# A change to a kernel

A Trainium2 kernel in raw Bass. Each change is traced through the code before it is run; then its result is given, and at the end why.

## The inputs

From the reference program:

~~~python
D_MODEL = 2048
BATCH = 1
SEQ = 512
DEPTH = 1
DEC_BATCH = 8
DEC_SEQ = 1
PAST_LEN = 256
PAGE_SIZE = 128
HEAD_DIM = 64
N_HEADS = 16
D_ATTN = N_HEADS * HEAD_DIM
D_CONV = D_MODEL - D_ATTN
CONV_W = 3
DIL_STEPS = 128
DILATIONS = (1, 4, 16)
WINDOWS = tuple(DIL_STEPS * d for d in DILATIONS)
W_MAX = max(WINDOWS)
N_BUCKETS = 32
MAX_EXACT = N_BUCKETS // 2
MAX_DIST = W_MAX
D_FF = ((8 * D_MODEL + 2) // 3 + 255) // 256 * 256
D_PLE = 256
EPS = 1e-6
SPLITS = [D_ATTN, 2 * D_ATTN, 3 * D_ATTN, 3 * D_ATTN + D_CONV, 3 * D_ATTN + 2 * D_CONV]
D_IN = 3 * D_ATTN + 3 * D_CONV
kernel_name = "hymba_dilated_swa_shortconv_step"
_drawn_inputs = setup_inputs
def setup_inputs(seed: int = 0) -> dict:
    key = jax.random.key(seed)
    ks = jax.random.split(key, 24)
    f32 = jnp.float32
    nrm = lambda k, shape, s=1.0: jax.random.normal(k, shape, f32) * s
    gain = lambda k, shape: 1.0 + 0.05 * jax.random.normal(k, shape, f32)
    L_buf = min(W_MAX, PAST_LEN)
    return {
        "x_prompt": nrm(ks[0], (BATCH, SEQ, D_MODEL)),
        "x_sample": nrm(ks[1], (DEC_BATCH, DEC_SEQ, D_MODEL)),
        "p_prompt": nrm(ks[2], (DEPTH, BATCH, SEQ, D_PLE)),
        "p_sample": nrm(ks[3], (DEPTH, DEC_BATCH, DEC_SEQ, D_PLE)),
        "cache_k": nrm(ks[4], (DEPTH, DEC_BATCH, L_buf, N_HEADS, HEAD_DIM)),
        "cache_v": nrm(ks[5], (DEPTH, DEC_BATCH, L_buf, N_HEADS, HEAD_DIM)),
        "state_conv": nrm(ks[6], (DEPTH, DEC_BATCH, CONV_W - 1, D_CONV)),
        "rel_bias": nrm(ks[7], (N_BUCKETS, N_HEADS), 0.5),
        "g_mix": gain(ks[8], (DEPTH, D_MODEL)),
        "w_in": nrm(ks[9], (DEPTH, D_MODEL, D_IN), D_MODEL ** -0.5),
        "q_norm": gain(ks[10], (DEPTH, HEAD_DIM)),
        "k_norm": gain(ks[11], (DEPTH, HEAD_DIM)),
        "conv_w": nrm(ks[12], (DEPTH, CONV_W, D_CONV), CONV_W ** -0.5),
        "g_attn_out": gain(ks[13], (DEPTH, D_ATTN)),
        "g_conv_out": gain(ks[14], (DEPTH, D_CONV)),
        "w_out": nrm(ks[15], (DEPTH, D_ATTN + D_CONV, D_MODEL), (D_ATTN + D_CONV) ** -0.5),
        "g_ffn": gain(ks[16], (DEPTH, D_MODEL)),
        "w_gate": nrm(ks[17], (DEPTH, D_MODEL, D_FF), D_MODEL ** -0.5),
        "w_up": nrm(ks[18], (DEPTH, D_MODEL, D_FF), D_MODEL ** -0.5),
        "w_down": nrm(ks[19], (DEPTH, D_FF, D_MODEL), D_FF ** -0.5),
        "g_ple": gain(ks[20], (DEPTH, D_MODEL)),
        "w_ple_gate": nrm(ks[21], (DEPTH, D_MODEL, D_MODEL), D_MODEL ** -0.5),
        "w_ple_proj": nrm(ks[22], (DEPTH, D_PLE, D_MODEL), D_PLE ** -0.5),
    }
def setup_inputs(seed=0):
    import zlib
    import numpy as np
    out = dict(_drawn_inputs(seed))
    spreads = {}
    factors = {'g_ple': 21.502}
    for name, (base, spread) in spreads.items():
        noise = np.random.default_rng([zlib.crc32(name.encode()), seed]).standard_normal(out[name].shape)
        drawn = base * np.exp(spread * noise) if base else spread * noise
        out[name] = __import__('jax').numpy.asarray(drawn.astype(out[name].dtype))
    for name, factor in factors.items():
        out[name] = (out[name] * factor).astype(out[name].dtype)
    return out
~~~

## The kernel

This version passes the check below. Parts that the changes do not touch are left out, as marked.

~~~python
from contextlib import ExitStack
import numpy as np
import concourse.bass as bass
from concourse import mybir
F32 = mybir.dt.float32
F32R = mybir.dt.float32r
ALU = mybir.AluOpType
ACT = mybir.ActivationFunctionType
X = mybir.AxisListType.X
P = 128
D_MODEL, SEQ, DEC, PAST = 2048, 512, 8, 256
HEADS, HD = 16, 64
# ... lines 13 to 19 left out
T = SEQ + DEC
HALF = T // 2
KT = D_MODEL // P
KA = D_ATTN // P
KC = D_CONV // P
QB = SEQ // P
KU = 8
UNIT = KU * P
RAW, HILO = 2, 4
KP2 = KT // 2
EARLY = KP2 // 2
FT = D_FF // P
PAIRS = FT
TURN = 4
DOWN = ((4,), (7, 7), (8, 7), (6, 5))
CHUNKS = len(DOWN)
KCACHE = PAST // P
# ... lines 37 to 40 left out
KINDS = (V_, K_, Q_, H_, C_, B_)
PAIR_UNITS = 2 * len(KINDS)
U_CONV = KA * PAIR_UNITS
U_ATTN = U_CONV + KT
U_G = U_ATTN + KT
G_UNITS = 7 * PAIRS
U_D = U_G + G_UNITS
# ... lines 48 to 52 left out
T_CONV = KA * len(KINDS)
T_ATTN = T_CONV + KT
T_D = T_ATTN + KT
# ... lines 56 to 61 left out
SQ_X = 0
SQ_CONV = SQ_X + 2 * (KC + KA - 1)
SQ_ATTN = SQ_X + 2 * (KC + KA)
SQ_FFN = SQ_ATTN
SQ_PLE = SQ_FFN + 2 * KT
N_X, N_CONV, N_ATTN, N_FFN, N_PLE = range(1, 6)
CONSTANTS = 13
# ... lines 69 to 75 stand in the diff
def bucket_table():
    dist = SEQ - 1 - np.arange(BIAS_W)
    n = np.maximum(dist, 1)
# ... lines 79 to 81 left out
    count = sum(((dist >= 0) & (dist % d == 0) & (dist <= d * DIL_STEPS)).astype(int) for d in DILATIONS)
# ... lines 83 to 90 left out
class Span:
    def __init__(self, first, per=0, turn=0):
        assert first % HILO == 0 and per % HILO == 0
        self.first, self.per, self.turn = first, per, turn
    def count(self, u):
        return self.turn * self.per + (self.first + u + 1)
    def landed(self, u):
        first = self.first - G_UNITS if self.first >= U_D else self.first
        return self.turn * (16 * self.per // RAW) + 16 * ((first + u) // RAW + 1)
def build(nc, cache_k, cache_v, state_conv, rel_bias, w_in, w_out, w_down, w_ple_gate, w_gate, w_up,
# ... lines 101 to 108 left out
    def sem(name):
        return ctx.enter_context(nc.semaphore(name))
# ... lines 111 to 118 left out
    rstd = sb("rstd", [P, T])
    gsq = sb("gsq", [P, T])
# ... lines 121 to 131 left out
    hid = sb("hid", [P, KT, T], scope=lower)
# ... lines 133 to 139 left out
    v_t = sb("v_t", [P, T], scope=mix)
    k_t = sb("k_t", [P, T], scope=mix)
    q_t = sb("q_t", [P, T], scope=mix)
# ... lines 143 to 194 left out
    after = ExitStack()
# ... lines 196 to 200 left out
    def halves(tile):
        return tile.rearrange("p (h t) -> p h t", h=2)
# ... lines 203 to 234 left out
    aux = ctx.enter_context(nc.psum_tensor("aux", [P, 4, 512], F32))
    BANK_S, BANK_D, BANK_T, BANK_O = range(4)
    def bank(at):
# ... lines 238 to 248 stand in the diff
    s_whi = sem("weights_hi_written")
    s_wlo = sem("weights_split")
    s_unit = sem("unit_multiplied")
    s_read = sem("product_read")
    s_x = sem("operand_tile_split")
    s_xhi = sem("operand_hi_written")
    l_table, l_state = sem("table_landed"), sem("state_landed")
# ... lines 256 to 262 stand in the diff
    s_qk, s_cols = sem("qk_normed"), sem("sample_cols")
    s_qkhi, s_khi2, s_qk2 = sem("qk_hi"), sem("k_hi_doubled"), sem("qk_split")
    s_nat, s_vhi, s_v2 = sem("v_transposed"), sem("v_hi"), sem("v_split")
    s_u, s_tap, s_conv = sem("u_ready"), sem("conv_tap"), sem("conv_ready")
    s_ident, s_sqs, s_zero, s_pad = (sem("identity_cleared"), sem("squares_step"), sem("squares_cleared"),
# ... lines 268 to 281 left out
    s_xspread = sem("first_rstd_transposed")
    s_xwide = sem("first_rstd_spread")
    s_wv = sem("cached_values_times_prob")
    s_nsum, s_nroot, s_ninv = sem("norm_summed"), sem("norm_root"), sem("norm_rstd")
    l_res = [sem(f"residual_landed{i}") for i in range(2)]
    s_h = sem("h_tile_summed")
    s_hsq, s_hsum = sem("h_tile_squared"), sem("h_squares_added")
    s_sig, s_f, s_fhi = sem("sigmoid"), sem("hidden_step"), sem("hidden_hi")
# ... lines 290 to 296 stand in the diff
    s_hi_a, s_hi_b = sem("late_hi_even_top"), sem("late_hi_odd")
    s_lo_a, s_lo_b = sem("late_split_even_top"), sem("late_split_odd")
    s_b12, s_parts, s_xphi, s_xp = (sem("half_scaled"), sem("parts_added"), sem("parts_hi"), sem("parts_split"))
    s_sum, s_cp, s_ev, s_c11, s_sc = (sem("blocks_added"), sem("products_copied"), sem("products_combined"),
# ... lines 301 to 310 left out
    def _(sp):
        def load(at, u, w, k0, nk, tile, width=P):
            if not (at.first + u < RAW):
                sp.wait_ge(s_wlo, at.count(u) - RAW)
                sp.sem_inc(s_freed, 1)
            sp.dma_start(wraw[:, u % RAW, 0:nk * width],
                         w[bass.ds(tile, 1), :, k0 * width:(k0 + nk) * width].squeeze(0)).then_inc(landed[u % RAW], 16)
        def load_x(g):
            sp.dma_start(hid[:, g * XP:(g + 1) * XP, :], x_tiles[:, g * XP:(g + 1) * XP, :]).then_inc(l_x[g], 16)
        def pair(at, j, first=False):
# ... lines 321 to 332 stand in the diff
        for part, m0 in enumerate((KT // 2, 0)):
            with sp.Fori(0, 2) as i:
                at = Span(U_CONV + part * KT // 2, 4, i)
                for b in range(4):
                    load(at, b, w_out, KA, KC, i * 4 + (m0 + b))
        with sp.Fori(0, KT // 4) as i:
# ... lines 339 to 341 left out
        def block(to, w, row, parity, tile, landed_at):
            sp.dma_start(to, w[bass.ds(tile + row, 1), :, parity * UNIT:(parity + 1) * UNIT].squeeze(0)
                         ).then_inc(landed_at, 16)
        def block_pair(i, first=False, last=False):
            for e, w in enumerate((w_gate, w_up)):
                if not (first and e == 0):
                    sp.wait_ge(s_sum, i * 8 + 4 * e)
                    sp.sem_inc(s_freed, 1)
# ... lines 350 to 356 left out
                if not (first and e == 0):
                    sp.wait_ge(s_wlo, i * 14 + (U_G + 7 * e - 7 + 5))
                    sp.sem_inc(s_freed, 1)
# ... lines 360 to 363 left out
        sp.wait_ge(s_o, 2 * KA)
        sp.wait_ge(s_out, 4 * KA)
        block_pair(0, first=True)
        with sp.Fori(1, PAIRS // 2 - 1) as i:
            block_pair(i)
# ... lines 369 to 375 stand in the diff
        sp.wait_ge(d_flo[0], 16)
        sp.wait_ge(d_flo[1], 16)
        for u in range(2):
            load(Span(U_D), u, w_down, 0, DOWN[0][0], u)
        for n in range(DOWN[0][0]):
            load_hidden(0, n)
        for m in range(2, KT):
            load(Span(U_D), m, w_down, 0, DOWN[0][0], m)
            if m == 4:
                sp.wait_ge(s_unit, U_D)
# ... lines 386 to 404 stand in the diff
        for i in range(KT // PT):
            load(Span(U_PLE), i, w_ple_proj, 0, KP, i, PT * P)
        with sp.Fori(0, KT // 2) as i:
# ... lines 408 to 411 left out
        sp.wait_ge(s_y, KT * 2)
        sp.dma_start(y_tiles[:, KT - 1, :], hid[:, KT - 1, :]).then_inc(d_last, 16)
    @block.tensor
    def _(pe):
        mm = nc.tensor.matmul
        def unit(at, u, operand, tiles, slot, first, last, ready=None, between=None, n0=0, signal=True, to=None):
            pe.wait_ge(s_wlo, at.count(u))
            to = acc_of(slot) if to is None else to
# ... lines 420 to 448 left out
        def attention(a, g, final=False):
# ... lines 450 to 517 left out
        def heads(j, a, g):
            if g == 8:
# ... lines 520 to 522 left out
                else:
                    pe.wait_ge(s_xwide, 1)
# ... lines 525 to 528 left out
                pe.wait_ge(s_sq, 2 * j + 2)
                spread_sum(headsum, sq).then_inc(s_ssq, 1)
            if g == 10:
# ... lines 532 to 538 stand in the diff
                done.then_inc(s_nat, 1)
            if g == 11 and a is not None:
                pe.wait_ge(s_out, 4 * a + 2)
        def pair(at, j, a):
            for g in range(PAIR_UNITS):
                n = g // 2
                if g % 2 == 0 and (a is not None or n >= 2):
# ... lines 546 to 556 stand in the diff
                                            ident[:, :])
                    nc.tensor.transpose(aux[:, BANK_D, 0:DEC], gsq[0:DEC, QB:QB + 1].broadcast_to([DEC, P]),
                                        ident[0:DEC, 0:DEC]).then_inc(s_xspread, 1)
                if a is not None:
                    attention(a, g)
# ... lines 562 to 564 left out
        for h in range(2):
            done = mm(aux[0:HEADS, BANK_S + h, 0:BIAS_W // 2], rel[:, :],
# ... lines 567 to 572 left out
        for i in range(2):
            pe.wait_ge(s_read, T_CONV + i - 1)
            unit(at, i, mixed, range(KC - 1), i, True, False, (s_x, KT + 1) if i == 0 else None, signal=False)
        unit(at, 0, mixed, (KC - 1,), 0, False, True, (s_x, KT + KC), n0=KC - 1)
        pe.wait_ge(s_sqs, SQ_CONV)
# ... lines 578 to 581 left out
        pe.wait_ge(s_ninv, N_CONV)
        pe.wait_ge(s_biased, 8 * (KA - 1))
        for b in range(QB):
            nc.tensor.transpose(aux[:, BANK_S, b * P:(b + 1) * P], gsq[:, b:b + 1].broadcast_to([P, P]), ident[:, :])
        nc.tensor.transpose(aux[:, BANK_D, 0:DEC], gsq[0:DEC, QB:QB + 1].broadcast_to([DEC, P]),
                            ident[0:DEC, 0:DEC]).then_inc(s_wide, 1)
        for i in range(2, KT):
            if i == 2:
                pe.wait_ge(s_v2, KA)
                pe.wait_ge(s_o, 2 * (KA - 1))
                unit(at, i, mixed, range(KC), None, True, True, to=spare)
                pe.wait_ge(s_wide, 2)
# ... lines 594 to 604 stand in the diff
            at = Span(U_ATTN, 4, i)
            for b in range(4):
                pe.wait_ge(s_read, i * 4 + (T_ATTN + b - 1))
                unit(at, b, mixed, range(KC, KT), b % 2, True, True, (s_x, KT + KC + 1) if b == 0 else None)
        def triple(to, w, u, p):
# ... lines 610 to 613 left out
            mm(to, w_h, hi, start=p == 0, stop=False)
            mm(to, w_h, lo, start=False, stop=False)
# ... lines 616 to 620 left out
        def first_products(at):
            for u in range(4):
                pe.wait_ge(s_wlo, at.count(u))
                if u in (0, 3):
                    pe.wait_ge(s_read, T_D - 1 + u // 3)
# ... lines 626 to 645 left out
        def gate_up(at, it, r, fresh=False):
# ... lines 647 to 649 left out
            for u in range(4 if first else 0, 7):
# ... lines 651 to 654 left out
                if u == 1:
                    pe.wait_ge(s_ev, it * 24 + (6 * r - 2))
                if u == 2:
                    pe.wait_ge(s_cp, it * 8 + (2 * r + 1))
                if u == 3:
                    pe.wait_ge(s_ev, it * 24 + 6 * r)
                if u == 5:
                    pe.wait_ge(s_ev, it * 24 + (6 * r + 1))
                if u == 6:
                    pe.wait_ge(s_ev, it * 24 + (6 * r + 2))
# ... lines 665 to 670 left out
        with pe.Fori(1, PAIRS // TURN) as it:
            for r in range(TURN):
                gate_up(Span(U_G, 7 * TURN, it), it, r)
# ... lines 674 to 699 stand in the diff
        for i in range(KT // PT):
            pe.wait_ge(s_wlo, at.count(i))
            for n in range(PT):
# ... lines 703 to 705 left out
                pe.wait_ge(s_read, T_PLE + m - 1)
                for kt in range(KP):
                    at_n = slice((kt * PT + n) * P, (kt * PT + n + 1) * P)
                    for h in range(2):
                        done = products(acc[:, m % 2, h, 0:HALF], whi[:, i % HILO, at_n], wlo[:, i % HILO, at_n],
# ... lines 711 to 715 left out
        pe.wait_ge(s_sqs, SQ_PLE)
        spread_sum(ones, acc_h).then_inc(s_nsum, 1)
        def gate(i):
            at = Span(U_GATE, 4, i)
            for b in range(2):
                pe.wait_ge(s_read, i * 2 + (T_GATE + b - 1))
# ... lines 722 to 726 left out
    def _(act):
        on = nc.scalar.activation
        def split(at, u, width=UNIT):
            act.wait_ge(landed[u % RAW], at.landed(u))
            if not (at.first + u < HILO):
                act.wait_ge(s_unit, at.count(u) - HILO)
            on(whi[:, u % HILO, 0:width], wraw[:, u % RAW, 0:width], ACT.Copy).then_inc(s_whi, 1)
        def root_of(tile, width):
            return on(halves(tile[:, :]), aux_sum, ACT.Sqrt, bias=EPS, scale=1.0 / width)
        def attention(a, g):
            if 1 <= g <= 8:
                c = g - 1
                w = (c % QB + 1) * P
                act.wait_ge(s_pt, 8 * a + (c + 1))
                if c >= 2:
                    act.wait_ge(s_pv, 4 * a + c // 2)
                on(pthi[:, 0:c % QB + 1, c % 2, :], aux[:, BANK_T, 0:w].rearrange("p (k f) -> p k f", f=P), ACT.Copy
                   ).then_inc(s_pthi, 1)
            if g <= 7:
                w = (g % QB + 1) * P
                act.wait_ge(s_nmax, 8 * a + (g + 1))
                on(prob[:, g % 2, 0:w], prob[:, g % 2, 0:w], ACT.Exp, bias=stats[:, 0:1],
                   accum_out=stats[:, 1:2]).then_inc(s_exp, 1)
            if g == 5:
                act.wait_ge(s_row, 5 * a + 2)
                on(row[:, :], row[:, :], ACT.Exp, bias=row_stats[:, 0:1], accum_out=row_stats[:, 1:2]
                   ).then_inc(s_sexp, 1)
        def q_hi(j):
            act.wait_ge(s_qk, 2 * j + 2)
            on(q_both[0][0:HD, :], q_t[0:HD, 0:SEQ], ACT.Copy)
            on(q_both[1][HD:P, :], q_t[HD:P, 0:SEQ], ACT.Copy).then_inc(s_qkhi, 1)
        def heads(j, a, g, last):
            if g == 7:
                if a is not None:
# ... lines 761 to 767 stand in the diff
                if a is not None:
                    act.wait_ge(s_qk, 2 * j)
                root_of(qk_rstd, HD).then_inc(s_root, 1)
                act.wait_ge(s_read, 6 * j + 3)
                on(sq[:, :], q_t[:, :], ACT.Square).then_inc(s_sq, 1)
                act.wait_ge(s_qk, 2 * j + 1)
                if a is not None:
# ... lines 775 to 786 left out
            if g == 10:
                act.wait_ge(s_nat, j + 1)
                if a is not None:
                    act.wait_ge(s_pv, 4 * a + 4)
                    act.wait_ge(s_v2, j)
                on(vhi[:, :, :], aux[:, BANK_T, :].rearrange("p (b f) -> p b f", b=QB), ACT.Copy).then_inc(s_vhi, 1)
                if not last:
                    q_hi(j)
# ... lines 795 to 804 stand in the diff
                       ).then_inc(s_nroot, 1)
                if a is not None:
                    attention(a, g)
# ... lines 808 to 813 left out
        def conv_hi(c):
            operand_hi(c, hid[:, KA + c, :], ROWS["conv"] + c).then_inc(s_xhi, 1)
# ... lines 816 to 822 stand in the diff
        for t in range(KT):
            if t % XP == 0:
                act.wait_ge(l_x[t // XP], 16)
            operand_hi(t, hid[:, t, :], ROWS["mix"] + t).then_inc(s_xhi, 1)
            if t == 4:
                act.wait_ge(s_table, 1)
                on(bias_sb.rearrange("h (a w) -> h a w", a=2), aux[0:HEADS, BANK_S:BANK_D + 1, 0:BIAS_W // 2], ACT.Copy
                   ).then_inc(s_bias, 1)
            if t in START_SPLITS:
                split(FIRST, START_SPLITS.index(t))
        split(FIRST, 2)
        split(FIRST, 3)
        def square_x(t):
            if t > 2:
                act.wait_ge(s_xadd, t - 2)
            on(x_sum if t == 0 else tmp[:, t % 2, :], hid[:, t, :], ACT.Square).then_inc(s_xsq, 1)
# ... lines 839 to 841 left out
        pair(Span((KA - 1) * PAIR_UNITS), KA - 1, KA - 2, last=True)
# ... lines 843 to 845 left out
        for i in range(KT):
            if i == 0:
                act.wait_ge(s_nsum, N_CONV)
                on(gsq[:, 0:QB], aux[:, BANK_D, 0:QB], ACT.Sqrt, bias=EPS, scale=1.0 / D_CONV)
                on(gsq[0:DEC, QB:QB + 1], aux[0:DEC, BANK_D, QB:QB + 1], ACT.Sqrt, bias=EPS, scale=1.0 / D_CONV
                   ).then_inc(s_nroot, 1)
# ... lines 852 to 866 stand in the diff
            w = 7 * r + v
            nn = it * 4 + r
            if v == 0:
                act.wait_ge(l_11, nn * 16 + 16)
                source = block_11
            elif v == 2:
                act.wait_ge(l_12, nn * 16 + 16)
                source = block_12
            elif v == 4:
                act.wait_ge(l_22[r % 2], it * 32 + (r // 2 * 16 + 16))
                source = block_22(r)
            else:
                act.wait_ge(s_sum, it * 16 + (4 * r + {1: 2, 3: 1, 5: 4, 6: 3}[v]))
                source = sum_2 if v in (1, 6) else sum_1
            act.wait_ge(s_unit, at.count(w) - HILO)
            on(whi[:, w % HILO, :], source, ACT.Copy).then_inc(s_whi, 1)
        def half_scaled(p):
# ... lines 884 to 887 left out
            on(b12[:, p % 2, :], hid[:, 2 * p, HALF:T], ACT.Copy, scale=cols[:, g0:g0 + 1]).then_inc(s_b12, 1)
# ... lines 889 to 899 left out
        def square_h(i):
# ... lines 901 to 903 left out
            on(acc_h if i == 0 else gsq[:, :], hid[:, i, :], ACT.Square).then_inc(s_hsq, 1)
# ... lines 905 to 931 left out
        def gate_up(at, it, r, fresh=False, last=False):
# ... lines 933 to 935 left out
            for u in range(7):
# ... lines 937 to 943 left out
                if u == 2:
                    if r % 2 == 0:
                        if not fresh:
                            act.wait_ge(d_flo[r // 2], it * 16)
                        to = gate_set[:, 0, 0:HALF]
                    else:
                        if not (fresh and r == 1):
                            act.wait_ge(s_f, i * 3 - 1)
                        to = up_t[:, 0, 0:HALF]
                    on(to, first_to(2) if first else bank(Z_), ACT.Copy).then_inc(s_cp, 1)
# ... lines 954 to 961 left out
                if first and u == 4:
                    act.wait_ge(s_nsum, N_FFN)
                    root_of(rstd, D_MODEL).then_inc(s_nroot, 1)
                if r % 2 == 1 and u == 0:
# ... lines 966 to 968 left out
                    else:
                        act.wait_ge(s_f, i * 3)
                        act.wait_ge(d_fhi, i * 16)
                    on(sig_t[:, :, :], gate_set, ACT.Sigmoid).then_inc(s_sig, 1)
                if r % 2 == 0 and u == 1 and not first:
                    hidden_hi(it * 2 + r // 2 - 1, tmp[:, (r // 2 + 1) % 2 * 2:(r // 2 + 1) % 2 * 2 + 2, :])
        def hidden_hi(i, source):
            act.wait_ge(s_f, i * 3 + 2)
            on(sig_t[:, :, :].bitcast(F32R), source, ACT.Copy).then_inc(s_fhi, 1)
        for r in range(TURN):
            gate_up(Span(U_G), 0, r, fresh=True)
        with act.Fori(1, PAIRS // TURN - 1) as it:
            for r in range(TURN):
                gate_up(Span(U_G, 7 * TURN, it), it, r)
        it = PAIRS // TURN - 1
# ... lines 984 to 994 stand in the diff
        act.wait_ge(s_f, PAIRS // 2 * 3)
        for b in range(4):
            first_copy(KT // 4 - 1, b)
            split(Span(U_CHUNK[1] - 4), HILO + b)
        for c in range(1, CHUNKS):
            if c == CHUNKS - 1:
                act.wait_ge(l_p, 16)
                act.wait_ge(s_unit, U_CHUNK[c])
                for t in range(KP):
                    on(p_slot(t)[:, 0, :], p_t[:, t, :], ACT.Copy).then_inc(s_phi, 1)
            with act.Fori(0, KT // 2) as i:
# ... lines 1006 to 1008 left out
                for b in range(2):
                    split(at, HILO + 2 + b)
                    if c == CHUNKS - 1:
                        m = i * 2 + b
                        act.wait_ge(s_read, i * 2 + (T_PLE - KT + b + 1))
# ... lines 1014 to 1018 left out
        root_of(rstd, D_MODEL).then_inc(s_nroot, 1)
        def gate(i, last_turn=False):
            at = Span(U_GATE, 4, i)
            for b in range(2):
                if not last_turn:
                    split(at, HILO + 2 * b)
                act.wait_ge(s_read, i * 2 + (T_GATE + b + 1))
                on(act_t[:, :], res[:, 0, :], ACT.Sigmoid).then_inc(s_sig, 1)
# ... lines 1027 to 1032 left out
    def _(dve):
        V = nc.vector
        def split(at, u, width=UNIT):
            dve.wait_ge(s_whi, at.count(u))
            V.tensor_tensor(wlo[:, u % HILO, 0:width], wraw[:, u % RAW, 0:width],
                            whi[:, u % HILO, 0:width].bitcast(F32), ALU.subtract).then_inc(s_wlo, 1)
        def scaled(out, slot, by, source=None):
            return V.tensor_tensor(halves(out), acc_of(slot) if source is None else source, halves(by[:, :]), ALU.mult)
# ... lines 1041 to 1043 left out
        def attention(a, g, final=False):
# ... lines 1045 to 1104 left out
            if g == 7:
# ... lines 1106 to 1109 left out
                for t in range(KCACHE):
                    V.tensor_tensor(cached(t), cached(t), p_cols[:, t, :].rearrange("p (b e) -> p b e", b=DEC)
                                    .unsqueeze(3).broadcast_to([P, DEC, 2, HD]), ALU.mult).then_inc(s_wv, 1)
                dve.wait_ge(s_wv, 3 * a + 2)
                V.tensor_tensor(cached(0), cached(0), cached(1), ALU.add).then_inc(s_wv, 1)
            if g == 8:
                V.tensor_tensor(out_s[:, :, :], qkv_s[:, 2, :].unsqueeze(2).broadcast_to([P, DEC, 2]),
                                p_cols[:, KCACHE, :].rearrange("p (b e) -> p b e", b=DEC), ALU.mult).then_inc(s_out, 1)
            if g == 10:
# ... lines 1119 to 1122 left out
                V.tensor_tensor(out_s[:, :, :], out_s[:, :, :],
                                aux[:, BANK_D, 0:DEC].unsqueeze(2).broadcast_to([P, DEC, 2]), ALU.add).then_inc(s_out, 1)
                dve.wait_ge(s_out, 4 * a + 2)
                for e in range(2):
                    V.tensor_copy(hid[e * HD:(e + 1) * HD, a, SEQ:T], out_s[e * HD:(e + 1) * HD, :, e]).then_inc(s_out, 1)
        def cached(t):
            return kv.rearrange("p (b t) (e d) -> p t b e d", t=KCACHE, e=2)[:, t, :, :, :]
        def keys_times_q(e):
            part = kv.rearrange("p (b t) f -> p b t f", t=KCACHE)[:, 4 * e:4 * e + 4, :, :]
            return V.tensor_tensor(part, part, aux[:, BANK_D, :].rearrange("p (b f) -> p b f", b=4)
                                   .unsqueeze(2).broadcast_to([P, 4, KCACHE, P]), ALU.mult)
        def norm_q(j, a):
            norm_head(q_t, ROWS["q"], 2 * j + 1)
            V.tensor_copy(qkv_s[:, 0, :], q_t[:, SEQ:T]).then_inc(s_cols, 1)
            if a is not None:
                dve.wait_ge(s_out, 4 * a + 1)
            V.tensor_copy(qkv_s[:, 2, :], v_t[:, SEQ:T]).then_inc(s_cols, 1)
        def q_lo(j):
            dve.wait_ge(s_qkhi, 2 * j + 2)
            for e in range(2):
                rows, others = slice(e * HD, (e + 1) * HD), slice((1 - e) * HD, (2 - e) * HD)
                done = V.tensor_tensor(q_both[e][others, :], q_t[rows, 0:SEQ], q_both[e][rows, :].bitcast(F32),
                                       ALU.subtract)
            done.then_inc(s_qk2, 1)
        def v_lo(j):
            dve.wait_ge(s_vhi, j + 1)
# ... lines 1149 to 1170 stand in the diff
            if g == 1:
                dve.wait_ge(s_unit, 12 * j + 2)
                if a is None:
                    V.tensor_copy(halves(v_t[:, :]), acc_of(0)).then_inc(s_read, 1)
                else:
                    dve.wait_ge(d_v, 16 * j)
                    scaled(v_t[:, :], 0, rstd).then_inc(s_read, 1)
            if g == 3:
                dve.wait_ge(s_unit, 12 * j + 4)
                if a is None:
                    V.tensor_copy(halves(k_t[:, :]), acc_of(1)).then_inc(s_read, 1)
                else:
                    dve.wait_ge(d_k, 16 * j)
# ... lines 1184 to 1196 stand in the diff
                    dve.wait_ge(s_conv, j)
                scaled(conv[:, :], 1, rstd).then_inc(s_read, 1)
            if g == 9:
                dve.wait_ge(s_unit, 12 * j + 10)
                scaled(gate_t[:, :], 0, rstd).then_inc(s_read, 1)
                dve.wait_ge(s_read, 6 * j + 5)
                if a is not None:
                    dve.wait_ge(d_u, 16 * j)
                V.tensor_tensor(u_t[:, 2:2 + T], conv[:, :], gate_t[:, :], ALU.mult).then_inc(s_u, 1)
                if not last:
                    norm_q(j, a)
            if g == 8:
                norm_head(k_t, ROWS["k"], 2 * j)
                V.tensor_copy(qkv_s[:, 1, :], k_t[:, SEQ:T]).then_inc(s_cols, 1)
# ... lines 1211 to 1221 left out
            if g == 11:
                dve.wait_ge(s_unit, 12 * j + 12)
                scaled(gate_t[:, :], 1, rstd).then_inc(s_read, 1)
# ... lines 1225 to 1227 left out
                dve.wait_ge(s_read, 6 * j + 6)
                dve.wait_ge(s_tap, 5 * j + 5)
                V.tensor_tensor(hid[:, j + KA, :], conv[:, :], gate_t[:, :], ALU.mult).then_inc(s_conv, 1)
# ... lines 1231 to 1264 left out
        def conv_lo(c):
            dve.wait_ge(s_xhi, KT + c + 1)
            operand_lo(c, hid[:, KA + c, :], ROWS["conv"] + c).then_inc(s_x, 1)
# ... lines 1268 to 1275 left out
        for t in range(KT):
            dve.wait_ge(s_xhi, t + 1)
            operand_lo(t, hid[:, t, :], ROWS["mix"] + t).then_inc(s_x, 1)
# ... lines 1279 to 1290 left out
        for i in range(KT):
            m = (KA + i) % KT
            if i == 0:
                dve.wait_ge(s_nroot, N_CONV)
                V.reciprocal(gsq[:, 0:QB], gsq[:, 0:QB])
                V.reciprocal(gsq[0:DEC, QB:QB + 1], gsq[0:DEC, QB:QB + 1]).then_inc(s_ninv, 1)
                dve.wait_ge(s_wide, 1)
                V.tensor_copy(rstd[:, 0:SEQ], aux[:, BANK_S, :])
                V.tensor_copy(rstd[:, SEQ:T], aux[:, BANK_D, 0:DEC]).then_inc(s_wide, 1)
                dve.wait_ge(s_wide, 2)
            else:
                split(at, i + HILO)
            dve.wait_ge(s_unit, U_CONV + i + 1)
            if i > 0:
                dve.wait_ge(s_h, i)
# ... lines 1306 to 1320 stand in the diff
            if i == KT - 1:
                dve.wait_ge(s_nroot, N_ATTN)
                V.reciprocal(rstd_attn[:, :], rstd_attn[:, :]).then_inc(s_ninv, 1)
# ... lines 1324 to 1344 left out
        def block_lo(at, r, v):
            w = 7 * r + v
            source = (block_11, sum_2, block_12, sum_1, block_22(r), sum_1, sum_2)[v]
# ... lines 1348 to 1359 left out
        def parts_added(p):
# ... lines 1361 to 1366 left out
            to, half, g1_minus = sums_of(p), b12[:, p % 2, :], odd_minus[:, p:p + 1]
# ... lines 1368 to 1584 left out
    def _(pool):
# ... lines 1586 to 1605 left out
        def attention(a, fresh=False):
            load_values(a)
            if fresh:
                store_skew(8, 10)
                store_skew(10, 12)
            pool.wait_ge(s_row, 5 * a + 1)
            apart()
            load_bias(a + 1)
            if fresh:
                store_skew(12, 14)
            pool.wait_ge(s_spv, a + 1)
            apart()
            load_keys(a + 1)
            if fresh:
                store_skew(14, 16)
            pool.wait_ge(s_biased, 8 * a + 8)
            apart()
            if fresh:
                pool.wait_ge(d_skew, 16 * 4)
            load_skew(a + 1)
            pool.wait_ge(s_o, 2 * a + 2)
            pool.wait_ge(s_out, 4 * a + 4)
            add_squares(acc_attn, hid[:, a, :], 4 * a + (SQ_X + 2))
        def store_rows(j):
            pool.wait_ge(s_read, 6 * j + 1)
            apart()
            pool.dma_start(v_tiles[:, bass.ds(j, 1), :].squeeze(1), v_t[:, :]).then_inc(d_v, 16)
            pool.wait_ge(s_qk, 2 * j + 1)
            apart()
            pool.dma_start(k_tiles[:, bass.ds(j, 1), :].squeeze(1), k_t[:, :]).then_inc(d_k, 16)
            pool.wait_ge(s_u, j + 1)
            apart()
            pool.dma_start(u_tail[:, bass.ds(j, 1), :].squeeze(1), u_t[:, SEQ:T + 2]).then_inc(d_u, 16)
# ... lines 1639 to 1662 left out
        pool.wait_ge(s_xspread, 1)
        for n in range(1, 4):
# ... lines 1665 to 1671 stand in the diff
        def pair(a, fresh=False):
            attention(a, fresh)
            store_rows(a + 1)
            pool.wait_ge(s_conv, a + 2)
            add_squares(acc_conv, hid[:, a + (KA + 1), :], 4 * a + (SQ_X + 4))
        pair(0, fresh=True)
        pool.wait_ge(d_skew2, 64)
        with pool.Fori(1, KA - 1) as a:
            pair(a)
        for i in range(KT):
            if i < 2:
                pool.wait_ge(s_conv, KC)
            else:
                pool.wait_ge(s_h, i - 1)
# ... lines 1686 to 1692 stand in the diff
        pool.wait_ge(d_v, 16 * KA)
        pool.wait_ge(d_k, 16 * KA)
        pool.wait_ge(d_u, 16 * KA)
        for m in range(KT):
            pool.wait_ge(s_h, m + (KT + 1))
            if m % 4 == 3:
                pool.dma_start(h_dram[:, m - 3:m + 1, :], hid[:, m - 3:m + 1, :]).then_inc(d_h[m // 4], 16)
        def store_hidden(i, s):
            pool.wait_ge(s_f, i * 3 + 3)
            apart()
            pool.dma_start(f_dram[:, bass.ds(i * 2, 2), 0, :], sig_t[:, :, :]).then_inc(d_fhi, 16)
            pool.dma_start(f_dram[:, bass.ds(i * 2, 2), 1, :], tmp[:, 2 * s:2 * s + 2, :]
                           ).then_inc(d_flo[s], 16)
# ... lines 1706 to 1722 left out
        pool.wait_ge(d_flo[0], 16 * (PAIRS // 4))
# ... lines 1724 to 1729 left out
        pool.wait_ge(d_flo[1], 16 * (PAIRS // 4))
# ... lines 1731 to 1787 left out
~~~

## The check

Each version is built for the chip and then run in the instruction-level simulator with its race detector on. The run must end, and the outputs must be finite and agree with the reference within bounds. A version can fail by a data race, a semaphore race, a deadlock, NaN or inf, wrong values, a read of memory that it has not written, or a refusal by the build. The simulator fills memory that was never written with NaN and refuses most reads of bytes that still belong to an earlier tile.

## Change 1, to the kernel above

~~~diff
--- before.py
+++ after.py
@@ -69,7 +69,7 @@
 PIECES = 8
 XP = KT // PIECES
 START_SPLITS = (1, 8)
-X_SQUARES = (range(0, 5), range(5, 10), range(10, KT))
+X_SQUARES = (range(0, 4), range(4, 8), range(8, 12), range(12, KT))
 X_OF = (0, 3, 1, 4, 5, 6, 2)
 Z_, X_, Y_, W_ = (0, 0), (0, 1), (1, 0), (1, 1)
 BANK_OF = (Z_, X_, Z_, Y_, W_, X_, Y_)
@@ -238,11 +238,13 @@
         return acc[:, at[0], at[1], 0:HALF]
     def pair_of(tile):
         return tile.rearrange("p n (h t) -> p n h t", h=2)
+    def first_down(m):
+        return (spare, spare_low, acc_of(0), acc_of(1))[m]
     def first_to(u):
         return aux[:, BANK_T, 0:HALF] if u == 2 else bank(BANK_OF[u])
     def acc_of(slot):
         return acc[:, slot, :, 0:HALF]
-    spare = aux[:, BANK_T:BANK_O + 1, 0:HALF]
+    spare, spare_low = aux[:, BANK_T:BANK_O + 1, 0:HALF], aux[:, BANK_S:BANK_D + 1, 0:HALF]
     aux_sum = (aux.rearrange("p b f -> p (b f)")[:, 0:2 * (1024 - HALF)]
                .rearrange("p (h t) -> p h t", h=2)[:, :, 0:HALF])
     landed = [sem(f"unit_landed{i}") for i in range(RAW)]
@@ -256,7 +258,7 @@
     l_x = [sem(f"x_tiles_landed{g}") for g in range(PIECES)]
     l_gains = sem("gains_landed")
     s_const, s_table, s_bias = sem("constants"), sem("bias_gathered"), sem("bias_rows")
-    s_xsq, s_xadd, s_vk = sem("x_squared"), sem("x_squares_added"), sem("first_vk_scaled")
+    s_xsq, s_xadd, s_vkq = sem("x_squared"), sem("x_squares_added"), sem("first_vkq_scaled")
     d_bias, d_skew, d_rows = sem("bias_stored"), sem("skew_stored"), sem("row_bias_stored")
     d_state = sem("old_state_passed_on")
     s_sq, s_ssq, s_root, s_inv = sem("squared"), sem("heads_summed"), sem("root_ready"), sem("inverse_ready")
@@ -290,7 +292,7 @@
     d_h = [sem(f"h_stored{g}") for g in range(4)]
     d_fhi, d_flo = sem("hidden_hi_stored"), [sem(f"hidden_lo_stored{i}") for i in range(2)]
     l_f0 = [sem(f"first_hidden_landed{n}") for n in range(DOWN[0][0])]
-    l_f = [sem(f"hidden_landed{c}") for c in range(CHUNKS)]
+    l_f = [[sem(f"hidden_landed{c}_{part}") for part in range(len(DOWN[c]))] for c in range(CHUNKS)]
     l_11, l_21, l_12 = sem("block11_landed"), sem("block21_landed"), sem("block12_landed")
     l_22 = [sem(f"block22_landed{i}") for i in range(2)]
     s_minus = sem("odd_columns_negated")
@@ -321,12 +323,12 @@
             for n, kind in enumerate(KINDS):
                 load(at, 2 * n, w_in, 0, KU, j + kind // P)
                 if first and n == 0:
-                    load_x(1)
-                    load_x(3)
+                    load_x(2)
                 load(at, 2 * n + 1, w_in, KU, KU, j + kind // P)
                 if first and n == 0:
-                    load_x(5)
-                    load_x(7)
+                    load_x(4)
+                    load_x(6)
+        load_x(0)
         pair(FIRST, 0, first=True)
         with sp.Fori(0, KA - 1) as a:
             pair(Span(PAIR_UNITS, PAIR_UNITS, a), a + 1)
@@ -369,7 +371,7 @@
         block_pair(PAIRS // 2 - 1, last=True)
         def load_hidden(c, n):
             sp.dma_start(f_slot(c, n).bitcast(F32), f_dram[:, F_CHUNK[c] + n, :, :]
-                         ).then_inc(l_f[c] if c else l_f0[n], 16)
+                         ).then_inc(l_f[c][n // DOWN[c][0]] if c else l_f0[n], 16)
         sp.wait_ge(s_wlo, U_D)
         sp.wait_ge(s_sum, 4 * PAIRS)
         sp.wait_ge(d_fhi, 16 * 2)
@@ -386,19 +388,20 @@
                 sp.wait_ge(s_ev, 6 * PAIRS)
                 sp.wait_ge(d_flo[0], 16 * 5)
                 sp.wait_ge(d_flo[1], 16 * 4)
-            for n in {4: (0,), 5: (1,), 6: (2,), 7: (3, 4), 8: (5,), 9: (6,), 10: (7,), 11: (8, 9)}.get(
-                    m, (m - 2,) if m > 11 else ()):
-                if n == 7:
-                    sp.wait_ge(d_fhi, 16 * (PAIRS // 2))
-                load_hidden(1, n)
-        sp.wait_ge(d_flo[0], 16 * (PAIRS // 4))
-        sp.wait_ge(d_flo[1], 16 * (PAIRS // 4))
+            if m >= 5:
+                load_hidden(1, m - 5)
+            if m == 12:
+                sp.wait_ge(d_fhi, 16 * (PAIRS // 2))
+                sp.wait_ge(d_flo[0], 16 * (PAIRS // 4))
+                sp.wait_ge(d_flo[1], 16 * (PAIRS // 4))
         for c in range(1, CHUNKS):
             after = sum(DOWN[c + 1]) if c + 1 < CHUNKS else 0
             for i in range(KT // 2):
                 at = Span(U_CHUNK[c] + 4 * i)
                 for b in range(4):
                     part = b // 2
+                    if c == 1 and i == 0 and b > 0:
+                        load_hidden(1, 10 + b)
                     load(at, b, w_down, F_CHUNK[c] + part * DOWN[c][0], DOWN[c][part], 2 * i + b % 2)
                     if b % 2 == 1 and 2 * i + part - 1 in range(after):
                         load_hidden(c + 1, 2 * i + part - 1)
@@ -532,7 +535,7 @@
                 if a is not None:
                     pe.wait_ge(s_pt2, 8 * a + 8)
                 else:
-                    pe.wait_ge(s_vk, 2)
+                    pe.wait_ge(s_vkq, 3)
                 pe.wait_ge(s_read, 6 * j + 3)
                 for b in range(QB):
                     done = nc.tensor.transpose(aux[:, BANK_T, b * P:(b + 1) * P], v_t[:, b * P:(b + 1) * P], ident[:, :])
@@ -546,11 +549,11 @@
                     pe.wait_ge(s_read, 6 * j + (n - 1))
                 unit(at, g, mixed, range(g % 2 * KU, (g % 2 + 1) * KU), n % 2, g % 2 == 0, g % 2 == 1,
                      (s_x, g * KU + 1) if a is None and g < 2 else None)
-                if a is None and g == 2:
+                if a is None and g == 5:
                     pe.wait_ge(s_bias, 1)
                     pe.wait_ge(s_xadd, KT - 1)
                     column_sums(x_sum).then_inc(s_nsum, 1)
-                if a is None and g == 4:
+                if a is None and g == 6:
                     pe.wait_ge(s_ninv, N_X)
                     for b in range(QB):
                         nc.tensor.transpose(aux[:, BANK_S, b * P:(b + 1) * P], gsq[:, b:b + 1].broadcast_to([P, P]),
@@ -594,11 +597,9 @@
             else:
                 pe.wait_ge(s_read, T_CONV + i - 1)
                 unit(at, i, mixed, range(KC), i % 2, True, True)
-            if i == 3:
-                pe.wait_ge(s_read, T_CONV + 3)
-            if 2 <= i <= PAIR_UNITS + 1:
-                attention(KA - 1, i - 2, final=True)
-            if i == 14:
+            if 3 <= i <= PAIR_UNITS + 2:
+                attention(KA - 1, i - 3, final=True)
+            if i == KT - 1:
                 pe.wait_ge(s_sqs, SQ_ATTN)
                 spread_sum(ones, acc_attn).then_inc(s_nsum, 1)
         with pe.Fori(0, 4) as i:
@@ -674,26 +675,25 @@
         def down_units(c, part):
             n0 = sum(DOWN[c][:part])
             return lambda n: f_slot(c, n), range(n0, n0 + DOWN[c][part])
+        pe.wait_ge(s_nroot, N_FFN)
         for b in range(4):
-            if b < 2:
-                pe.wait_ge(s_ev, 6 * PAIRS - 2 * (1 - b))
-            if b == 0:
+            if b >= 2:
                 pe.wait_ge(s_cp, 2 * PAIRS)
-            else:
-                pe.wait_ge(s_read, T_D + b - 1)
+                pe.wait_ge(s_ev, 6 * PAIRS)
             unit(Span(U_D), b, *down_units(0, 0), b % 2, True, True,
-                 between=(lambda n: pe.wait_ge(l_f0[n], 16)) if b == 0 else None)
+                 between=(lambda n: pe.wait_ge(l_f0[n], 16)) if b == 0 else None, to=first_down(b))
         with pe.Fori(1, KT // 4) as i:
             for b in range(4):
                 pe.wait_ge(s_read, i * 4 + (T_D + b - 1))
                 unit(Span(U_D, 4, i), b, *down_units(0, 0), b % 2, True, True)
         for c in range(1, CHUNKS):
-            pe.wait_ge(l_f[c], 16 * sum(DOWN[c]))
             with pe.Fori(0, KT // 2) as i:
                 at = Span(U_CHUNK[c], 4, i)
+                pe.wait_ge(l_f[c][0], 16 * DOWN[c][0])
                 for b in range(2):
                     pe.wait_ge(s_read, i * 2 + (T_D + c * KT + b - 1))
                     unit(at, b, *down_units(c, 0), b, True, False)
+                pe.wait_ge(l_f[c][1], 16 * DOWN[c][1])
                 for b in range(2):
                     unit(at, 2 + b, *down_units(c, 1), b, False, True)
         at = Span(U_PLE)
@@ -761,7 +761,7 @@
                     act.wait_ge(s_ssq, 2 * j)
                 act.wait_ge(s_read, 6 * j + 3)
                 if a is None:
-                    act.wait_ge(s_vk, 2)
+                    act.wait_ge(s_vkq, 3)
                 on(sq[:, :], k_t[:, :], ACT.Square).then_inc(s_sq, 1)
             if g == 8:
                 act.wait_ge(s_ssq, 2 * j + 1)
@@ -795,10 +795,10 @@
         def pair(at, j, a, last=False):
             for g in range(PAIR_UNITS):
                 split(at, g + HILO)
-                if a is None and g < 3:
+                if a is None and g < 4:
                     for t in X_SQUARES[g]:
                         square_x(t)
-                if a is None and g == 3:
+                if a is None and g == 5:
                     act.wait_ge(s_nsum, N_X)
                     on(gsq[:, 0:QB], aux[:, BANK_D, 0:QB], ACT.Sqrt, bias=EPS, scale=1.0 / D_MODEL)
                     on(gsq[0:DEC, QB:QB + 1], aux[0:DEC, BANK_D, QB:QB + 1], ACT.Sqrt, bias=EPS, scale=1.0 / D_MODEL
@@ -816,7 +816,7 @@
         def operand_hi(m, source, gain):
             return on(mixed(m)[:, 0, :], source, ACT.Copy, scale=cols[:, gain:gain + 1])
         act.dma_start(cols[:, :], gains).then_inc(l_gains, 16)
-        for g in range(0, PIECES, 2):
+        for g in range(1, PIECES, 2):
             act.dma_start(hid[:, g * XP:(g + 1) * XP, :], x_tiles[:, g * XP:(g + 1) * XP, :]).then_inc(l_x[g], 16)
         act.dma_start(state_t[:, :, :], old_state).then_inc(l_state, 16)
         act.wait_ge(l_gains, 16)
@@ -852,15 +852,15 @@
             split(at, i + HILO)
             if i == 1:
                 q_hi(KA - 1)
-            if 2 <= i <= PAIR_UNITS + 1:
-                attention(KA - 1, i - 2)
+            if 3 <= i <= PAIR_UNITS + 2:
+                attention(KA - 1, i - 3)
             if i < KA - 1:
                 operand_hi(KC + i, hid[:, i, :], ROWS["attn"] + i).then_inc(s_xhi, 1)
-            if i == 12:
+            if i == 13:
                 act.wait_ge(s_o, 2 * KA)
                 act.wait_ge(s_out, 4 * KA)
                 operand_hi(KT - 1, hid[:, KA - 1, :], ROWS["attn"] + KA - 1).then_inc(s_xhi, 1)
-            if i == 14:
+            if i == KT - 1:
                 act.wait_ge(s_nsum, N_ATTN)
                 root_of(rstd_attn, D_ATTN).then_inc(s_nroot, 1)
         def block_hi(at, it, r, v):
@@ -984,11 +984,14 @@
         for r in range(TURN):
             gate_up(Span(U_G + 7 * TURN * it), it, r, last=r == TURN - 1)
         hidden_hi(PAIRS // 2 - 1, tmp[:, 2:4, :])
-        def first_copy(i, b):
+        def first_copy(i, b, source=None):
             m = i * 4 + b
             act.wait_ge(s_unit, m + (U_D + 1))
-            on(halves(hid[:, m, :]), acc_of(b % 2), ACT.Copy).then_inc(s_read, 1)
-        with act.Fori(0, KT // 4 - 1) as i:
+            on(halves(hid[:, m, :]), acc_of(b % 2) if source is None else source, ACT.Copy).then_inc(s_read, 1)
+        for b in range(4):
+            first_copy(0, b, first_down(b))
+            split(Span(U_D), HILO + b, DOWN[0][0] * P)
+        with act.Fori(1, KT // 4 - 1) as i:
             for b in range(4):
                 first_copy(i, b)
                 split(Span(U_D, 4, i), HILO + b, DOWN[0][0] * P)
@@ -1149,22 +1152,13 @@
             V.tensor_tensor(vlo[:, :, :], aux[:, BANK_T, :].rearrange("p (b f) -> p b f", b=QB),
                             vhi[:, :, :].bitcast(F32), ALU.subtract).then_inc(s_v2, 1)
         def heads(j, a, g, last):
-            if a is None and g < 3:
+            if a is None and g < 4:
                 for t in X_SQUARES[g]:
                     if t > 0:
                         dve.wait_ge(s_xsq, t + 1)
                         if t > 1:
                             dve.wait_ge(s_xadd, t - 1)
                         V.tensor_tensor(x_sum, x_sum, tmp[:, t % 2, :], ALU.add).then_inc(s_xadd, 1)
-            if a is None and g == 3:
-                dve.wait_ge(s_nroot, N_X)
-                V.reciprocal(gsq[:, 0:QB], gsq[:, 0:QB])
-                V.reciprocal(gsq[0:DEC, QB:QB + 1], gsq[0:DEC, QB:QB + 1]).then_inc(s_ninv, 1)
-            if a is None and g == 4:
-                dve.wait_ge(s_xspread, 1)
-                V.tensor_copy(rstd[:, 0:SEQ], aux[:, BANK_S, :])
-                V.tensor_copy(rstd[:, SEQ:T], aux[:, BANK_D, 0:DEC]).then_inc(s_xwide, 1)
-                dve.wait_ge(s_xwide, 1)
             if a is None and g == 5:
                 dve.wait_ge(d_bias, 16)
                 V.memset(u_t[:, 0:2], 0.0).then_inc(s_pad, 1)
@@ -1184,13 +1178,22 @@
                     scaled(k_t[:, :], 1, rstd).then_inc(s_read, 1)
             if g == 5:
                 dve.wait_ge(s_unit, 12 * j + 6)
-                if a is not None:
+                if a is None:
+                    V.tensor_copy(halves(q_t[:, :]), acc_of(0)).then_inc(s_read, 1)
+                    dve.wait_ge(s_nroot, N_X)
+                    V.reciprocal(gsq[:, 0:QB], gsq[:, 0:QB])
+                    V.reciprocal(gsq[0:DEC, QB:QB + 1], gsq[0:DEC, QB:QB + 1]).then_inc(s_ninv, 1)
+                else:
                     dve.wait_ge(s_qkhi, 2 * j)
-                scaled(q_t[:, :], 0, rstd).then_inc(s_read, 1)
-                if a is None:
-                    dve.wait_ge(s_read, 2)
-                    for tile in (v_t, k_t):
-                        V.tensor_tensor(tile[:, :], tile[:, :], rstd[:, :], ALU.mult).then_inc(s_vk, 1)
+                    scaled(q_t[:, :], 0, rstd).then_inc(s_read, 1)
+            if a is None and g == 6:
+                dve.wait_ge(s_xspread, 1)
+                V.tensor_copy(rstd[:, 0:SEQ], aux[:, BANK_S, :])
+                V.tensor_copy(rstd[:, SEQ:T], aux[:, BANK_D, 0:DEC]).then_inc(s_xwide, 1)
+                dve.wait_ge(s_xwide, 1)
+                dve.wait_ge(s_read, 3)
+                for tile in (k_t, q_t, v_t):
+                    V.tensor_tensor(tile[:, :], tile[:, :], rstd[:, :], ALU.mult).then_inc(s_vkq, 1)
             if g == 7:
                 dve.wait_ge(s_unit, 12 * j + 8)
                 if a is not None:
@@ -1306,15 +1309,17 @@
             scaled(act_t[:, :], i % 2, rstd, spare if i == 2 else None).then_inc(s_read, 1)
             dve.wait_ge(s_read, T_CONV + i + 1)
             dve.wait_ge(l_res[i % 2], 16 * (i // 2 + 1))
+            if i == KT - 1:
+                dve.wait_ge(s_sqs, SQ_CONV + 1)
             V.tensor_tensor(hid[:, m, :], act_t[:, :], res[:, i % 2, :], ALU.add).then_inc(s_h, 1)
             if i == 0:
                 split(at, HILO)
                 norm_q(KA - 1, KA - 2)
             if i == 1:
                 q_lo(KA - 1)
-            if 2 <= i <= PAIR_UNITS + 1:
-                attention(KA - 1, i - 2, final=True)
-            if i < KA - 1 or i == 12:
+            if 3 <= i <= PAIR_UNITS + 2:
+                attention(KA - 1, i - 3, final=True)
+            if i < KA - 1 or i == 13:
                 t = min(i, KA - 1)
                 dve.wait_ge(s_xhi, KT + KC + t + 1)
                 operand_lo(KC + t, hid[:, t, :], ROWS["attn"] + t).then_inc(s_x, 1)
@@ -1665,7 +1670,7 @@
             pool.wait_ge(s_unit, 4 + n)
             store_skew(2 * n, 2 * n + 2)
         pool.dma_start(old_passed, state_conv[0, :, 1, :]).then_inc(d_state, 16)
-        pool.wait_ge(s_vk, 2)
+        pool.wait_ge(s_vkq, 3)
         store_rows(0)
         pool.wait_ge(s_conv, 1)
         add_squares(acc_conv, hid[:, KA, :], SQ_X)
@@ -1686,7 +1691,7 @@
             pool.dma_start(res[:, i % 2, :], x_tiles[:, (KA + i) % KT, :]).then_inc(l_res[i % 2], 16)
             if i == 6:
                 load_values(KA - 1)
-            if i == 12:
+            if i == KT - 1:
                 pool.wait_ge(s_o, 2 * KA)
                 pool.wait_ge(s_out, 4 * KA)
                 add_squares(acc_attn, hid[:, KA - 1, :], SQ_CONV)
~~~

### Trace

1. Hunks, in order.
- X_SQUARES goes from three ranges to four.
- `first_down` and `spare_low` (aux banks S, D) are added.
- `s_vk` becomes `s_vkq`. `l_f` becomes one semaphore per part.
- SP loads x pieces 0,2,4,6.
- Chunk 1 hidden loads and their `d_fhi`/`d_flo` waits move.
- PE: the first column sum moves to g=5 and the rstd transposes to g=6. The last attention shifts by one, and the attention-norm sum moves to i=15. The first four down units get new PSUM targets, with per-part `l_f` waits.
- ACT: the same shifts, ACT issues odd x pieces, and the first four copies take a source.
- DVE: q is copied unscaled and k, q, v are scaled at g=6. A `s_sqs` wait is added at i=15, and attention shifts.
- Pool: `s_vkq` 3, and the last add_squares moves to i=15.

2. x pieces. SP issues 0, then 2, 4, 6. ACT's `range(1, PIECES, 2)` issues 1,3,5,7. Each `l_x[g]` gets exactly one 16, so `act.wait_ge(l_x[t // XP], 16)` has one source.

3. Squares. The ranges 0-3, 4-7, 8-11, 12-15 cover 16 tiles. Tile 3 reuses tmp[1], held by tile 1, and waits `s_xadd` 1, which is the add of tile 1. Tile 15 waits 13, the add of tile 13. The sum of 15 adds matches PE's `s_xadd, KT - 1`.

4. Can the g=5 chain deadlock?
- ACT splits unit 9 on `s_unit` 6, which is PE unit 5. Its raw load needs `s_wlo` 8, the DVE split of unit 7 at g=3.
- PE runs unit 5, then the column sum. ACT takes the root.
- DVE has waited `s_unit` 6, copies q (`s_read` 3), waits nroot and raises `s_ninv`.
- PE unit 6 needs `s_wlo` 7 and `s_read` 2, both earlier. It then waits `s_ninv` and transposes. DVE at g=6 waits `s_xspread`.
There is no back edge. DVE also waits `d_bias` at g=5. That store's issue point is left out; if it followed Pool's `s_xspread` wait there would be a cycle, but Pool's printed lines after that wait only store skew.

5. The scaling. `rstd` is complete by `dve.wait_ge(s_xwide, 1)`, and the copies of v, k, q by `s_read` 3. ACT's first square waits `s_vkq` 3, as do PE's v transposes and Pool's `store_rows(0)`. ACT's q square follows on the same queue behind the same wait. DVE's later `norm_head` reads come behind the square, head-sum and root chain. PE unit 8 reuses acc slot 0 only after `s_read` 3, the q copy. The scaling therefore has no unsynchronised read. `x_sum` now lives until PE g=5, and its storage is left out. If it lay in q_t, the unscaled q copy would race; no printed line puts it there.

6. The conv phase loses `pe.wait_ge(s_read, T_CONV + 3)` at i=3. Unit 2 sits in `spare` (T, O). Attention g=0 now comes at i=3; it formerly came at i=2 with `spare` unread. Attention g=1 now comes at i=4, behind that unit's `wait_ge(s_read, T_CONV + 3)`. The removed wait is thus reproduced exactly. Banks S and D are released by `s_wide` 2 at i=2.

7. Last attention, tail. g=10 falls at i=13 on PE, ACT and DVE; `operand_hi` and `operand_lo` of tile 7 also move to 13. Pool at i=15 waits `s_h` 14 (DVE i=13), issues residual 15, then waits `s_o` 16 and `s_out` 32. DVE at i=15 writes hid[(8+15)%16 = 7], which Pool's square reads. `SQ_CONV + 1` = 31 is that square, since SQ_ATTN is 32. Pool does not need `s_h` 16, so no cycle arises. PE sums after SQ_ATTN, ACT roots at i=15, and DVE's existing i=15 wait follows.

8. Pool's `load_values(KA - 1)` stays at i=6. If it waits on the key reduction, DVE can only reach i=6, attention g=3, before residual 7 is needed. Formerly it reached g=4. The reduction's position is left out. ACT's row exponential at g=5 waits `s_row` 5a+2, which suggests the keys are consumed a few steps earlier. This place stays open but moderate.

9. Down, first four units.
- Targets are spare, spare_low, acc 0, acc 1, each [P,2,HALF], one bank per half.
- `pe.wait_ge(s_nroot, N_FFN)` covers ACT's reading of aux_sum, and ACT's earlier copy of `first_to(2)` precedes it on the queue.
- Units 2 and 3 wait `s_cp` 88 and `s_ev` 264, the full set the old b=0,1 waits reached.
- In the loop at i=1, b=0 waits T_D+3, the copy of unit 2 from acc 0. b=1 waits T_D+4, unit 3 from acc 1.
- ACT copies four with matching sources, then loops i=1,2, and the kept tail does i=3. All 16 are copied.

10. `l_f` counts. Chunk 1: n//7 gives 7 and 7. Chunk 2: n//8 gives 8 and 7. Chunk 3: n//6 gives 6 and 5. PE waits 16 times exactly these, and only the full sum is awaited, as the Trainium skill's DMA page requires. SP issues n=0..10 at m=5..15, and 11, 12, 13 at b=1,2,3. The loads between need only splits of chunk units 0 and 1, which do not need PE's part 1, so nothing hangs.

11. Is the source data stored for chunk 1? Tiles 4..17 are pairs 2..8. The m=4 waits `d_flo[0]` 5 and `d_flo[1]` 4 cover the low halves. ACT's `d_fhi, i * 16` wait with i=21 precedes its last gate/up `s_whi` copies, which PE awaits through DVE's `s_wlo` before its last gate/up units. SP's `s_unit, U_D` therefore covers the high halves.

12. Space reuse. Before, slot (1,7) loaded after the full `d_fhi` wait; now at m=12 it loads just before. If that slot overlays sig_t, Pool's last store is unordered with it. The slot map is left out. Slots 8 to 13 and chunk 2 stay behind the waits.

13. Weighing. The printed chains close with matching counts. The riskiest new access with a closing line is `first_down` into the aux banks, closed by `pe.wait_ge(s_nroot, N_FFN)`. The lost ordering of load (1,7) is the main doubt and would be a data race; the `load_values` placement is second. Neither is established by a printed line, so the forecast is a narrow pass.

Verdict before the run: it passes the check (chance of passing: 59 in 100).

### Result

The version passed the check. It also gave the right result on a Trainium2 chip.

## Why change 1 passed

A near version failed with a data race:

~~~text
RaceCondition: Single-core race (core 0)
WRITE(hid) without proper synchronization with prior op READ(hid) which is Pool instruction #124, but this WRITE is only synchronized with Pool instructions through #106.
Prior Instruction I-10888 :  PL TensorTensor wait:S[squares_step]>=30 out=[dt.float32@gsq_set:[[520, 128], [1, 520]]] in=[dt.float32@hid_set+3640:[[8320, 128], [1, 520]], dt.float32@hid_set+3640:[[8320, 128], [1, 520]]] op=AluOpType.mult  update:S[squares_step]++1
[cut]
~~~

From that version to this one:

~~~diff
--- before.py
+++ after.py
@@ -1310,4 +1310,6 @@
             dve.wait_ge(s_read, T_CONV + i + 1)
             dve.wait_ge(l_res[i % 2], 16 * (i // 2 + 1))
+            if i == KT - 1:
+                dve.wait_ge(s_sqs, SQ_CONV + 1)
             V.tensor_tensor(hid[:, m, :], act_t[:, :], res[:, i % 2, :], ALU.add).then_inc(s_h, 1)
             if i == 0:
~~~

The easiest place to break is tile 7 of `hid`. The change moves Pool's last `add_squares(acc_attn, hid[:, KA - 1, :], SQ_CONV)` from i == 12 to `i == KT - 1`, after the residual DMA of that trip. With KA = 8 and KT = 16, DVE's write at i = 15 goes to m = (8+15)%16 = 7, the tile Pool squares. `l_res` shows that the residual landed, but that DMA is now issued before the square. In the kernel before the change, residuals 13 to 15 followed the square on Pool's queue, which is likely what ordered this write (the body of `add_squares` is not printed).

The near version lacked `dve.wait_ge(s_sqs, SQ_CONV + 1)`. Its message names Pool's TensorTensor with `wait:S[squares_step]>=30`, reading `hid_set+3640`, and 3640 = 7*520, so tile 7. The write knew Pool only through #106, while the read is #124. SQ_CONV = 2*(8+8-1) = 30 and the square raises the count to 31, exactly the added wait. The write is not named by engine, but the two differing lines identify DVE's residual add.

The deciding rule comes from the message and the code: a write over bytes that another engine has read needs a wait that covers that read, direct or through other engines.

The trace in hindsight. The forecast was right. Step 7 decided it: it placed the write on tile 7 and matched `SQ_CONV + 1` = 31 to Pool's square. Step 13 named `first_down` as the riskiest new access with a closing line, and the load of slot (1,7) as the main doubt.

Step 1 is false in "The first four down units get new PSUM targets": `first_down` moves only units 0 and 1, to `spare` and `spare_low`, while units 2 and 3 keep `acc_of(0)` and `acc_of(1)`, as `b % 2` gave before. Step 4 is false in "only store skew": Pool's printed lines after `s_xspread` also send `old_passed` and run `store_rows(0)`. Step 10 is false in "splits of chunk units 0 and 1": hidden load 13 precedes the b = 3 weight load, and the b = 2 load waits only through unit 0's split.

Steps 4, 5, 8 and 12 leaned on left-out lines. The pass settles in the simulator that `d_bias` and `load_values` make no deadlock, and that `x_sum` and slot (1,7) make no race.

To carry over. When a reader is moved past the DMA whose landing had ordered a later overwrite, check that the overwriting engine still has a wait that covers that reader, such as one on its own completion count, with the tile index and count worked out for the last trip.
